# A change to a kernel

A Trainium2 kernel in raw Bass. Each change is traced through the code before it is run; then its result is given, and at the end why.

## The inputs

From the reference program:

~~~python
D_MODEL = 2048
BATCH = 1
SEQ = 1024
DEPTH = 1
DEC_BATCH = 8
DEC_SEQ = 16
PAST_LEN = 256
CHUNK = 64
Q_BLOCK = 128
D_ATTN = 1024
N_HEADS = 8
N_KV_HEADS = 2
HEAD_DIM = 128
KV_DIM = N_KV_HEADS * HEAD_DIM
N_IDX_HEADS = 16
IDX_DIM = 64
TOPK_MAX = 256
D_SSM = 1024
SSM_GROUP = 16
N_SSM_GROUPS = D_SSM // SSM_GROUP
SSM_STATE = 64
D_MIX = D_ATTN + D_SSM
RMS_EPS = 1e-6
IN_SIZES = (D_ATTN, KV_DIM, KV_DIM, N_IDX_HEADS * IDX_DIM, IDX_DIM, N_IDX_HEADS, D_ATTN, D_SSM, D_SSM)
IN_COLS = sum(IN_SIZES)
kernel_name = "hymba_dsa_s5_streaming_step"
_drawn_inputs = setup_inputs
def setup_inputs(seed: int = 0) -> dict:
    key = jax.random.key(seed)
    ks = jax.random.split(key, 32)
    f32 = jnp.float32
    def nrm(k, shape, sd):
        return sd * jax.random.normal(k, shape, f32)
    G, P, Cg = N_SSM_GROUPS, SSM_STATE, SSM_GROUP
    b_ada = jnp.concatenate([nrm(ks[20], (DEPTH, 2 * D_MODEL), 0.02),
                             1.0 + nrm(ks[21], (DEPTH, D_MODEL), 0.02)], axis=-1)
    return {
        "x_prompt": nrm(ks[0], (BATCH, SEQ, D_MODEL), 1.0),
        "x_sample": nrm(ks[1], (DEC_BATCH, DEC_SEQ, D_MODEL), 1.0),
        "c_prompt": nrm(ks[2], (BATCH, D_MODEL), 1.0),
        "c_sample": nrm(ks[3], (DEC_BATCH, D_MODEL), 1.0),
        "cache_k": nrm(ks[4], (DEPTH, DEC_BATCH, PAST_LEN, N_KV_HEADS, HEAD_DIM), 1.0),
        "cache_v": nrm(ks[5], (DEPTH, DEC_BATCH, PAST_LEN, N_KV_HEADS, HEAD_DIM), 1.0),
        "cache_idx_k": nrm(ks[6], (DEPTH, DEC_BATCH, PAST_LEN, IDX_DIM), 1.0),
        "state_ssm_re": nrm(ks[7], (DEPTH, DEC_BATCH, G, P), 0.1),
        "state_ssm_im": nrm(ks[8], (DEPTH, DEC_BATCH, G, P), 0.1),
        "w_ada": nrm(ks[9], (DEPTH, D_MODEL, 3 * D_MODEL), 0.1 * D_MODEL ** -0.5),
        "b_ada": b_ada,
        "g_pre": 1.0 + nrm(ks[10], (DEPTH, D_MODEL), 0.02),
        "g_post": 1.0 + nrm(ks[11], (DEPTH, D_MODEL), 0.02),
        "w_in": nrm(ks[12], (DEPTH, D_MODEL, IN_COLS), D_MODEL ** -0.5),
        "lambda_re": -0.5 + nrm(ks[13], (DEPTH, G, P), 0.01),
        "lambda_im": jnp.pi * jnp.arange(P, dtype=f32)[None, None, :] + nrm(ks[14], (DEPTH, G, P), 0.01),
        "log_dt": jax.random.uniform(ks[15], (DEPTH, G), f32, math.log(1e-3), math.log(1e-1)),
        "b_re": nrm(ks[16], (DEPTH, G, P, Cg), (0.5 / Cg) ** 0.5),
        "b_im": nrm(ks[17], (DEPTH, G, P, Cg), (0.5 / Cg) ** 0.5),
        "c_re": nrm(ks[18], (DEPTH, G, Cg, P), (0.5 / P) ** 0.5),
        "c_im": nrm(ks[19], (DEPTH, G, Cg, P), (0.5 / P) ** 0.5),
        "d_skip": nrm(ks[22], (DEPTH, D_SSM), 1.0),
        "w_glu": nrm(ks[23], (DEPTH, D_SSM, D_SSM), D_SSM ** -0.5),
        "b_glu": nrm(ks[24], (DEPTH, D_SSM), 0.01),
        "w_out": nrm(ks[25], (DEPTH, D_MIX, D_MODEL), D_MIX ** -0.5),
    }
def setup_inputs(seed=0):
    import zlib
    import numpy as np
    out = dict(_drawn_inputs(seed))
    spreads = {}
    factors = {'g_post': 4.104, 'lambda_re': 3.687, 'b_glu': 8.0}
    for name, (base, spread) in spreads.items():
        noise = np.random.default_rng([zlib.crc32(name.encode()), seed]).standard_normal(out[name].shape)
        drawn = base * np.exp(spread * noise) if base else spread * noise
        out[name] = __import__('jax').numpy.asarray(drawn.astype(out[name].dtype))
    for name, factor in factors.items():
        out[name] = (out[name] * factor).astype(out[name].dtype)
    return out
~~~

## The kernel

This version passes the check below. Parts that the changes do not touch are left out, as marked.

~~~python
from contextlib import ExitStack
import concourse.bass as bass
import concourse.mybir as mybir
from concourse.alu_op_type import AluOpType as ALU
ACT = mybir.ActivationFunctionType
AX_X = mybir.AxisListType.X
F32 = mybir.dt.float32
F32R = mybir.dt.float32r
BF16 = mybir.dt.bfloat16
I32 = mybir.dt.int32
P = 128
D_MODEL = 2048
KB = D_MODEL // P
SEQ = 1024
DEC_B, DEC_S, PAST = 8, 16, 256
TOK = SEQ + DEC_B * DEC_S
NT = TOK // P
TC, NTC = 384, 3
# ... lines 19 to 25 left out
GROUPS, CH, STATE = 64, 16, 64
PAIRS = GROUPS // 2
STEP = 8
NSTEP = TOK // STEP
PSTEP = SEQ // STEP
TAPS = 2 * STEP - 1
# ... lines 32 to 34 left out
PAIR_BATCH = 4
BATCHES = PAIRS // PAIR_BATCH
HALF = KB // 2
# ... lines 38 to 57 left out
def after(eng, signal, count):
    if not isinstance(count, int) or count > 0:
        eng.wait_ge(signal, count)
def prepare(nc, io, keep, scr):
    cT = keep["cT"]
    xT, shared, ident, vecT, mod = keep["xT"], keep["shared_base"], keep["ident"], keep["vecT"], keep["mod"]
    with ExitStack() as ctx:
        signals = cleared_after(nc, ctx)
        def sb(name, shape, dt=F32):
            return ctx.enter_context(nc.sbuf_tensor(name, shape, dt))
        def sem(name):
            return new_signal(nc, signals, name)
# ... lines 70 to 72 left out
        def at(name, shape, dt=F32):
# ... lines 74 to 104 left out
        taps = at("taps", [CH, 2 * PAIR_BATCH, TAPS, CH])
# ... lines 106 to 113 left out
        rows_in, s5_in, c_in = sem("rows_in"), sem("s5_in"), sem("c_in")
# ... lines 115 to 125 left out
        taps_ok, taps_out, p_out, q_out, tabs_out = sem("taps_ok"), sem("taps_out"), sem("p_out"), sem("q_out"), sem("tabs_out")
        skip_ok, bbar_ok, pow_ok = sem("skip_ok"), sem("bbar_ok"), sem("pow_ok")
        taps_zero, bslot_ok, w_step, passed = sem("taps_zero"), sem("bslot_ok"), sem("w_step"), sem("passed")
        block = ctx.enter_context(nc.Block())
# ... lines 130 to 255 left out
        def _(dve):
# ... lines 257 to 335 left out
            A = lambda i: ang[:, i]
# ... lines 337 to 442 left out
        def _(pe):
            M, TR = nc.tensor.matmul, nc.tensor.transpose
# ... lines 445 to 524 left out
SLICES = [(c, TC) for c in range(0, TOK, TC)]
# ... lines 526 to 530 left out
def project_in(nc, io, keep, scr):
    cT = keep["cT"]
    ident, mod, xT, maskb = keep["ident"], keep["mod"], keep["xT"], keep["maskb"]
    with ExitStack() as ctx:
        signals = cleared_after(nc, ctx)
        def sb(name, shape, dt=F32):
            return ctx.enter_context(nc.sbuf_tensor(name, shape, dt))
        def sem(name):
            return new_signal(nc, signals, name)
# ... lines 540 to 542 left out
        w_hi = sb("w_hi", [P, 2, HALF, P], F32R)
        w_lo = sb("w_lo", [P, 2, HALF, P], F32R)
# ... lines 545 to 553 left out
        ps_z = [ctx.enter_context(nc.psum_tensor(f"ps_z{i}", [P, 512], F32)) for i in range(NTC)]
# ... lines 555 to 558 left out
        w_hi_ok, w_lo_ok, w_used = [sem("w_hi0"), sem("w_hi1")], [sem("w_lo0"), sem("w_lo1")], sem("w_used")
        z_done, z_out = sem("z_done"), sem("z_out")
# ... lines 561 to 588 left out
        block = ctx.enter_context(nc.Block())
# ... lines 590 to 614 left out
        def _(act):
# ... lines 616 to 635 left out
            def block_(G, col, perm, m=P, next_m=P):
                high(1, G, m)
                if next_m:
                    high(0, G + 1, next_m)
                store(G, col, m, perm)
# ... lines 641 to 657 left out
            for k in range(KB):
                act.wait_ge(affine_ok, 2 * k + 2)
                nc.scalar.activation(h_hi[:, k], xT[:, k], ACT.Copy).then_inc(hi_ok, 1)
# ... lines 661 to 680 left out
        def _(dve):
            V = nc.vector
            def low(h, G, m=P):
                dve.wait_ge(w_hi_ok[h], G + 1)
                V.tensor_tensor(w_lo[:, h, :, 0:m], w_raw[:, h, :, 0:m], w_hi[:, h, :, 0:m].bitcast(F32),
                                ALU.subtract).then_inc(w_lo_ok[h], 1)
# ... lines 687 to 713 left out
            def rounds(tile, at, n):
                keys = width(tile)[0]
                for r in range(n):
                    dve.wait_ge(top, at + 2 * r)
                    dve.sem_inc(passed, 1)
                    V.max(top8[:], score[:, 0:keys]).then_inc(top, 1)
                    dve.wait_ge(top, at + 2 * r + 1)
                    dve.sem_inc(passed, 1)
                    V.match_replace(score[:, 0:keys], top8[:], score[:, 0:keys], CHOSEN).then_inc(top, 1)
            def block_(G, tile, at, m=P, next_m=P):
                low(1, G, m)
                if tile is not None:
                    rounds(tile, at, 4)
                if next_m:
                    low(0, G + 1, next_m)
                if tile is not None:
                    rounds(tile, at + 8, 4)
# ... lines 731 to 748 left out
            for (c0, n, perm, tile), g0 in zip(SEGMENTS, base_of):
# ... lines 750 to 768 left out
                at = P * (tile * (tile + 1) // 2)
# ... lines 770 to 773 left out
        def _(pe):
            M, TR = nc.tensor.matmul, nc.tensor.transpose
            def products(i, c, n, k, h, m):
                kk, cols, out = HALF * h + k, slice(c, c + n), ps_z[i][0:m, 0:n]
# ... lines 778 to 780 left out
            def block_(G, m=P):
                for h in range(2):
                    pe.wait_ge(w_lo_ok[h], G + 1)
                    for i, (c, n) in enumerate(SLICES):
                        if h == 0:
                            pe.wait_ge(z_read[i], G)
                        for k in range(HALF):
                            ins = products(i, c, n, k, h, m)
                        if h == 1:
                            ins.then_inc(z_done, 1)
                    if h == 0:
                        ins.then_inc(w_used, 1)
            def first_block():
                for h in range(2):
                    pe.wait_ge(w_lo_ok[h], 1)
                    for k in range(HALF):
                        pe.wait_ge(lo_ok, HALF * h + k + 1)
                        for i, (c, n) in enumerate(SLICES):
                            ins = products(i, c, n, k, h, P)
                            if h == 1 and k == HALF - 1:
                                ins.then_inc(z_done, 1)
                    if h == 0:
                        ins.then_inc(w_used, 1)
            def scores(tile):
# ... lines 805 to 812 left out
                for u, (hp, h2, c, w) in enumerate(units(tile), first_unit[tile]):
                    if u >= 4:
                        pe.wait_ge(s_relu, u - 3)
                    half = slice(64 * h2, 64 * h2 + 64)
                    ins = M(ps_s[u % 4][:, 0:w], iqT[half, hp, :], ikT[half, c:c + w], start=True, stop=True)
                    ins.then_inc(s_mm, 1)
            def gate_unit(U):
                pe.wait_ge(g_dma, U * 32 + 16)
                pe.sem_inc(passed, 1)
                for k in range(KB):
                    v = k % 4
                    ins = M(ps_w[32 * v:32 * v + 32, 0:GATE_COLS], cT[:, k, :], wg[:, k, :], start=k < 4, stop=k >= KB - 4)
                ins.then_inc(g_mm, 1)
            first_block()
            with pe.Fori(1, 8) as i:
                block_(i)
            block_(8, 80)
            for (c0, n, perm, tile), g0 in zip(SEGMENTS, base_of):
# ... lines 831 to 833 left out
                with pe.Fori(0, n) as i:
                    block_(i + g0)
                    if g0 != base_of[-1]:
                        gate_unit(i + (g0 - base_of[0]))
def scan_states(nc, io, out, keep, scr):
    tabs, ident = keep["s5_tabs"], keep["ident"]
    with ExitStack() as ctx:
        signals = cleared_after(nc, ctx)
        def sb(name, shape, dt=F32):
            return ctx.enter_context(nc.sbuf_tensor(name, shape, dt))
        def sem(name):
            return new_signal(nc, signals, name)
        uy = sb("uy", [P, GROUPS, NSTEP])
        p_in = sb("p_in", [P, PAIRS, 2, P])
        q_out = sb("q_out", [P, PAIRS, 2, P])
        toep = sb("toep", [P, GROUPS, P])
# ... lines 850 to 852 left out
        hist = sb("hist", [P, 2, 2, PAIR_BATCH, NSTEP])
        dec_b = sb("dec_b", [P, 2, 2, PAIR_BATCH, 2 * DEC_B])
        dec_t = sb("dec_t", [P, 4, PAIR_BATCH, DEC_B])
        state_rows = sb("state_rows", [P, 2, 2, P])
        h0 = sb("h0", [P, 2, DEC_B, PAIRS])
        last = sb("last", [P, 2, DEC_B + 1, PAIRS])
        ps_b = ctx.enter_context(nc.psum_tensor("ps_b", [P, 2, 2, 512], F32))
        ps_y = ctx.enter_context(nc.psum_tensor("ps_y", [P, 4, 512], F32))
        u_in, p_land, q_land, t_land, h0_in = (sem(n) for n in ("u_in", "p_land", "q_land", "t_land", "h0_in"))
        rot_dve, rot_pool, rot_ok = sem("rot_dve"), sem("rot_pool"), sem("rot_ok")
        b_mm, b_read, products, turned, scanned = (sem(n) for n in ("b_mm", "b_read", "products", "turned", "scanned"))
        backs, hist_ok, dec_copied, dec_ok, dec_step = (sem(n) for n in ("backs", "hist_ok", "dec_copied", "dec_ok", "dec_step"))
        y_mm, y_copied, y_out, zeroed, h0_T, h0_ok, stepped = (sem(n) for n in ("y_mm", "y_copied", "y_out", "zeroed", "h0_T", "h0_ok", "stepped"))
        last_T, last_copied, state_out = sem("last_T"), sem("last_copied"), sem("state_out")
        zt = scr["zt"]
        block = ctx.enter_context(nc.Block())
        DVE_PAIRS = 22
        def last_rows(ri):
# ... lines 871 to 887 stand in the diff
                for s in range(STEP):
                    sp.dma_start(scr["y"].rearrange("(g c) t -> c g t", c=CH)[:, g, s * NSTEP:s * NSTEP + NSTEP],
                                 uy[CH * s:CH * s + CH, g]).then_inc(y_out, 16)
            for ri, (name_d, name_p) in enumerate((("ssm_re_sample", "ssm_re_prompt"), ("ssm_im_sample", "ssm_im_prompt"))):
                sp.wait_ge(last_copied, 2)
                sp.dma_start(out[name_d][0].rearrange("(h b) (j g) p -> (b j) h (g p)", h=2, g=2), state_rows[:, ri]).then_inc(state_out, 16)
                sp.dma_start(out[name_p][0, 0].rearrange("(j g) p -> j (g p)", g=2), last_rows(ri)).then_inc(state_out, 16)
            sp.wait_ge(y_out, 16 * 2 * STEP)
            sp.wait_ge(state_out, 64)
        def rotations(E, eng, done, pairs, work):
# ... lines 898 to 903 left out
            r, i = rot[:, 0, pairs], rot[:, 1, pairs]
            n = pairs.stop - pairs.start
            step(E.memset(r[:, :, 0:1], 1.0))
            step(E.memset(i[:, :, 0:1], 0.0))
            step(E.tensor_copy(r[:, :, 1:2], tabs[:, 1, pairs].unsqueeze(2)))
            step(E.tensor_copy(i[:, :, 1:2], tabs[:, 2, pairs].unsqueeze(2)))
            m = 1
            while m < PSTEP:
                settle()
                if m > 1:
                    a, b = r[:, :, m // 2], i[:, :, m // 2]
                    t = [work[:, k, pairs, 0] for k in range(3)]
# ... lines 916 to 922 left out
                    lo, hi = slice(1, m), slice(m + 1, 2 * m)
                    er, ei = (x[:, :, m:m + 1].broadcast_to([P, n, m - 1]) for x in (r, i))
                    w0, w1 = work[:, 0, pairs, 0:m - 1], work[:, 1, pairs, 0:m - 1]
# ... lines 926 to 934 left out
        work = toep[:].rearrange("p g n -> p (g n)")[:, 0:3 * PAIRS * 64].rearrange("p (a j n) -> p a j n", a=3, j=PAIRS)
        @block.gpsimd
        def _(pool):
            G = nc.gpsimd
            rotations(G, pool, rot_pool, slice(DVE_PAIRS, PAIRS), work)
# ... lines 940 to 978 left out
        def _(act):
            for b in range(BATCHES):
                act.wait_ge(y_mm, b + 1)
                for e in range(2):
                    dst = uy[:, 8 * b + e:8 * b + 8:2].rearrange("p (a c) n -> p a c n", a=2)
                    src = ps_y[:, 2 * e:2 * e + 2, 0:2 * NSTEP].rearrange("p a (c n) -> p a c n", c=2)
                    nc.scalar.activation(dst, src, ACT.Copy).then_inc(y_copied, 1)
            act.wait_ge(last_T, 2)
            nc.scalar.activation(state_rows[:].rearrange("p r h q -> p (r h q)"), ps_y[:, 0], ACT.Copy).then_inc(last_copied, 1)
            nc.scalar.activation(part[0:PAIRS, 0:2, 0, :], ps_y[0:PAIRS, 1, 0:2 * P].rearrange("p (r q) -> p r q", r=2),
                                 ACT.Copy).then_inc(last_copied, 1)
        @block.vector
        def _(dve):
# ... lines 992 to 1000 left out
            for b in range(BATCHES):
# ... lines 1002 to 1027 left out
                for k, (e, x) in enumerate(((0, 0), (1, 1), (0, 1), (1, 0))):
# ... lines 1029 to 1037 left out
        def _(pe):
            M, TR = nc.tensor.matmul, nc.tensor.transpose
            pe.wait_ge(h0_in, 32)
# ... lines 1041 to 1044 left out
            def inputs(b):
                if b:
                    pe.wait_ge(b_read, b)
                for j in range(PAIR_BATCH):
                    pair = PAIR_BATCH * b + j
                    for ri in range(2):
                        for g in range(2):
                            ins = M(ps_b[64 * g:64 * g + 64, ri, j // 2, (j % 2) * NSTEP:(j % 2 + 1) * NSTEP],
                                    p_in[:, pair, ri, 64 * g:64 * g + 64], uy[:, 2 * pair + g, :], start=True, stop=True)
                ins.then_inc(b_mm, 1)
            def outputs(b):
# ... lines 1056 to 1058 left out
                for g in range(2):
                    for j in range(PAIR_BATCH):
                        group = 2 * (PAIR_BATCH * b + j) + g
                        M(bank(j, g), toep[:, group, :], uy[:, group, :], start=j % 2 == 0, stop=False)
                pe.wait_ge(hist_ok, b + 1)
                pe.wait_ge(dec_ok, b + 1)
                for j in range(PAIR_BATCH):
                    for ri in range(2):
                        for g in range(2):
                            half = slice(64 * g, 64 * g + 64)
                            ins = M(bank(j, g), q_out[half, PAIR_BATCH * b + j, ri, :], hist[half, b % 2, ri, j, :],
                                    start=False, stop=ri == 1 and j % 2 == 1)
                ins.then_inc(y_mm, 1)
            pe.wait_ge(p_land, 16)
# ... lines 1073 to 1083 stand in the diff
                for h in range(2):
                    ins = TR(ps_y[:, 0, (2 * ri + h) * P:(2 * ri + h + 1) * P],
                             last[:, ri, 4 * h:4 * h + 4].rearrange("p b j -> p (b j)"), ident[:])
            ins.then_inc(last_T, 1)
            for ri in range(2):
                ins = TR(ps_y[0:PAIRS, 1, ri * P:ri * P + P], last[:, ri, DEC_B, :], ident[:])
            ins.then_inc(last_T, 1)
def gate_states(nc, io, keep, scr):
    vecT, mix_hi, mix_lo = keep["vecT"], keep["ssm_hi"], keep["ssm_lo"]
    NB = 1024 // P
    QUART = NB // 2
    with ExitStack() as ctx:
        signals = cleared_after(nc, ctx)
        def sb(name, shape, dt=F32):
            return ctx.enter_context(nc.sbuf_tensor(name, shape, dt))
        def sem(name):
            return new_signal(nc, signals, name)
        v_hi, v_lo = sb("v_hi", [P, NB, TOK], F32R), sb("v_lo", [P, NB, TOK], F32R)
        y_in = sb("y_in", [P, 2, TOK])
        w_raw = sb("g_raw", [P, 2, QUART, P])
        w_hi, w_lo = sb("g_hi", [P, 2, QUART, P], F32R), sb("g_lo", [P, 2, QUART, P], F32R)
        zs = sb("zs", [P, TOK])
        s1, s2 = sb("s1", [P, TOK]), sb("s2", [P, TOK])
        ps_z = [ctx.enter_context(nc.psum_tensor(f"ps_g{i}", [P, 512], F32)) for i in range(NTC)]
        yl = [sem("yl0"), sem("yl1")]
        gelu_ok, v_hi_ok, v_lo_ok = sem("gelu_ok"), sem("v_hi_ok"), sem("v_lo_ok")
        w_in = [sem("gw_in0"), sem("gw_in1")]
        w_hi_ok, w_lo_ok = [sem("gw_hi0"), sem("gw_hi1")], [sem("gw_lo0"), sem("gw_lo1")]
        w_used, z_done, sig_ok, zs_in, zsig_ok = sem("gw_used"), sem("gz_done"), sem("sig_ok"), sem("zs_in"), sem("zsig_ok")
        v_sum, gated, gated_z, zgated, mixed, m_hi, passed = (sem(n) for n in ("v_sum", "gated", "gated_z", "zgated", "mixed", "m_hi", "passed_g"))
        wv = io["w_glu"][0].rearrange("(k p) n -> p k n", p=P)
        zt = scr["zt"]
        block = ctx.enter_context(nc.Block())
        @block.sync
        def _(sp):
            def load_w(i):
                for h in range(2):
                    sp.dma_start(w_raw[:, h], wv[:, QUART * h:QUART * h + QUART, bass.ds(i * P, P)]).then_inc(w_in[h], 16)
            for k in range(NB):
                if k >= 2:
                    sp.wait_ge(gelu_ok, k - 1)
                sp.dma_start(y_in[:, k % 2], scr["y"][k * P:k * P + P, :]).then_inc(yl[k % 2], 16)
                if k == 1:
                    load_w(0)
            sp.dma_start(zs[:], zt[ZS0:ZS0 + P, :]).then_inc(zs_in, 16)
            with sp.Fori(1, NB) as i:
                sp.wait_ge(zgated, i)
                sp.dma_start(zs[:], zt[bass.ds(i * P + ZS0, P), :]).then_inc(zs_in, 16)
        @block.scalar
        def _(act):
            A = nc.scalar.activation
            def load_w(i):
                for h in range(2):
                    act.wait_ge(w_lo_ok[h], i)
                    act.dma_start(w_raw[:, h], wv[:, QUART * h:QUART * h + QUART, bass.ds(i * P, P)]).then_inc(w_in[h], 16)
            def high(h, i):
                act.wait_ge(w_in[h], (i + 1) * 16)
                if h == 0:
                    after(act, w_used, i)
                else:
                    after(act, z_done, i * NTC)
                A(w_hi[:, h], w_raw[:, h], ACT.Copy).then_inc(w_hi_ok[h], 1)
            high(0, 0)
            high(1, 0)
            for k in range(NB):
                act.wait_ge(yl[k % 2], 16 * (k // 2 + 1))
                if k >= 2:
# ... lines 1151 to 1158 stand in the diff
                A(s2[:], zs[:], ACT.Sigmoid).then_inc(zsig_ok, 1)
                if not last:
                    load_w(i + 1)
                    high(0, i + 1)
                for t, (c, n) in enumerate(SLICES):
                    act.wait_ge(z_done, i * NTC + t + 1)
                    if t == 0:
                        after(act, gated, i)
                    act.sem_inc(passed, 1)
                    A(s1[:, c:c + n], ps_z[t][:, 0:n], ACT.Sigmoid, bias=bias(i)).then_inc(sig_ok, 1)
                if not last:
                    high(1, i + 1)
                act.wait_ge(mixed, i + 1)
                act.sem_inc(passed, 1)
                A(mix_hi[:, bass.ds(i, 1)].rearrange("p a t -> p (a t)"), s1[:], ACT.Copy).then_inc(m_hi, 1)
            def bias(i):
                return vecT[:, bass.ds(i + 64, 1)]
            act.wait_ge(v_lo_ok, NB)
            block_(0, False)
# ... lines 1178 to 1183 stand in the diff
            def low(h, i):
                dve.wait_ge(w_hi_ok[h], i + 1)
                V.tensor_tensor(w_lo[:, h], w_raw[:, h], w_hi[:, h].bitcast(F32), ALU.subtract).then_inc(w_lo_ok[h], 1)
            low(0, 0)
            low(1, 0)
            for k in range(NB):
                dve.wait_ge(v_hi_ok, k + 1)
                V.tensor_tensor(v_lo[:, k], (s1, s2)[k % 2][:], v_hi[:, k].bitcast(F32), ALU.subtract).then_inc(v_lo_ok, 1)
            def block_(i, last):
                row = lambda t: t[:, bass.ds(i, 1)].rearrange("p a t -> p (a t)")
                dve.wait_ge(zsig_ok, i + 1)
                V.tensor_tensor(zs[:], zs[:], s2[:], ALU.mult).then_inc(v_sum, 1)
                if not last:
                    low(0, i + 1)
                dve.wait_ge(v_sum, i * 2 + 1)
                V.tensor_tensor(s2[:], row(v_hi).bitcast(F32), row(v_lo).bitcast(F32), ALU.add).then_inc(v_sum, 1)
                dve.wait_ge(v_sum, i * 2 + 2)
                V.tensor_tensor(zs[:], s2[:], zs[:], ALU.mult).then_inc(gated_z, 1)
                dve.wait_ge(sig_ok, i * NTC + NTC)
                dve.wait_ge(gated_z, i + 1)
                V.tensor_tensor(s1[:], s1[:], zs[:], ALU.mult).then_inc(mixed, 1)
                dve.wait_ge(mixed, i + 1)
                dve.sem_inc(zgated, 1)
                if not last:
                    low(1, i + 1)
                dve.wait_ge(m_hi, i + 1)
                V.tensor_tensor(row(mix_lo), s1[:], row(mix_hi).bitcast(F32), ALU.subtract).then_inc(gated, 1)
            block_(0, False)
            with dve.Fori(1, NB - 1) as i:
                block_(i, False)
            block_(NB - 1, True)
        @block.tensor
        def _(pe):
            M = nc.tensor.matmul
            def block_(i):
                for h in range(2):
# ... lines 1220 to 1227 stand in the diff
                            M(o, w_hi[:, h, k], v_lo[:, kk, cols], start=False, stop=False)
                            ins = M(o, w_lo[:, h, k], v_hi[:, kk, cols], start=False, stop=kk == NB - 1)
                        if h == 1:
# ... lines 1231 to 1237 stand in the diff
    ident, kT, v_nat = keep["ident"], keep["kT"], keep["v_nat"]
    with ExitStack() as ctx:
        signals = cleared_after(nc, ctx)
        def sb(name, shape, dt=F32):
            return ctx.enter_context(nc.sbuf_tensor(name, shape, dt))
        def sem(name):
            return new_signal(nc, signals, name)
# ... lines 1245 to 1252 left out
        block = ctx.enter_context(nc.Block())
        W = KV_HEADS * HD
        def results(t):
            if t < NT - 1:
                rows_ = slice(t * P, t * P + P)
                return (out["k_prompt"][0, 0, rows_].rearrange("t h d -> t (h d)"),
                        out["v_prompt"][0, 0, rows_].rearrange("t h d -> t (h d)"), out["idx_k_prompt"][0, 0, rows_])
            return (out["k_sample"][0].rearrange("b t h d -> (b t) (h d)"),
                    out["v_sample"][0].rearrange("b t h d -> (b t) (h d)"),
                    out["idx_k_sample"][0].rearrange("b t d -> (b t) d"))
        @block.sync
        def _(sp):
            sp.dma_start(kT[:], scr["zt"][K0:V0].rearrange("(h d) t -> d h t", d=HD)).then_inc(kv_in, 16)
            sp.dma_start(vT[:], scr["zt"][V0:IQ0].rearrange("(h d) t -> d h t", d=HD)).then_inc(kv_in, 16)
            sp.dma_start(ikT[:], scr["zt"][IK0:IW0]).then_inc(kv_in, 16)
            for t in range(NT):
                k, v, ik = results(t)
                sp.wait_ge(kv_ok, t + 1)
                sp.wait_ge(ik_ok, t + 1)
                sp.dma_start(k, rows[:, t % 2, 0:W]).then_inc(kv_out[t % 2], 16)
                sp.dma_start(v, rows[:, t % 2, W:2 * W]).then_inc(kv_out[t % 2], 16)
                sp.dma_start(ik, ik_rows[:, t % 2]).then_inc(kv_out[t % 2], 16)
            sp.wait_ge(kv_out[0], 48 * ((NT + 1) // 2))
            sp.wait_ge(kv_out[1], 48 * (NT // 2))
        @block.scalar
        def _(act):
            for t in range(NT):
                act.wait_ge(kv_T, t + 1)
                if t >= 2:
                    act.wait_ge(kv_out[t % 2], 48 * (t // 2))
                    act.wait_ge(v_ok, t - 1)
                nc.scalar.activation(rows[:, t % 2], ps_kv[t % 2][:], ACT.Copy).then_inc(kv_ok, 1)
        @block.vector
        def _(dve):
            for t in range(NT):
                dve.wait_ge(kv_T, t + 1)
                if t >= 2:
                    dve.wait_ge(kv_out[t % 2], 48 * (t // 2))
                nc.vector.tensor_copy(ik_rows[:, t % 2], ps_ik[t % 2][:, 0:IDX_DIM]).then_inc(ik_ok, 1)
                if t < NT - 1:
                    dve.wait_ge(kv_ok, t + 1)
                    nc.vector.tensor_copy(v_nat[:, t], rows[:, t % 2, W:2 * W]).then_inc(v_ok, 1)
        @block.tensor
        def _(pe):
            pe.wait_ge(kv_in, 48)
            for t in range(NT):
                cols = slice(t * P, t * P + P)
                if t >= 2:
                    pe.wait_ge(kv_ok, t - 1)
                    pe.wait_ge(ik_ok, t - 1)
                nc.tensor.transpose(ps_ik[t % 2][:, 0:IDX_DIM], ikT[:, cols], ident[0:IDX_DIM, 0:IDX_DIM])
                for h in range(2 * KV_HEADS):
                    src = (kT if h < KV_HEADS else vT)[:, h % KV_HEADS, cols]
                    ins = nc.tensor.transpose(ps_kv[t % 2][:, h * HD:h * HD + HD], src, ident[:])
                ins.then_inc(kv_T, 1)
def attend_prompt(nc, io, keep, scr):
# ... lines 1309 to 1314 left out
    with ExitStack() as ctx:
        signals = cleared_after(nc, ctx)
        def sb(name, shape, dt=F32):
            return ctx.enter_context(nc.sbuf_tensor(name, shape, dt))
        def sem(name):
            return new_signal(nc, signals, name)
# ... lines 1321 to 1331 left out
        sig_ok, gate_ok, gate_used = sem("asig_ok"), sem("gate_ok"), sem("gate_used")
        logits_mm, logits_ok, bias_ok, exp_ok, recip_ok, probs_ok = (
            sem(n) for n in ("logits_mm", "logits_ok", "bias_ok", "exp_ok", "recip_ok", "probs_ok"))
        turned, turned_read, av_mm, att_ok, hi_ok, lo_ok = (
            sem(n) for n in ("p_turned", "p_turned_read", "av_mm", "att_ok", "att_hi_ok", "att_lo_ok"))
        zt = scr["zt"]
        banks = lambda t: (t + 4) // 4
        before = [sum(banks(t) for t, _ in units[:n]) for n in range(N + 1)]
        fills = [[sum(banks(t) > g for t, _ in units[:n]) for n in range(N + 1)] for g in range(2)]
        block = ctx.enter_context(nc.Block())
        @block.sync
        def _(sp):
            for t in range(TILES):
                if t >= 2:
                    sp.wait_ge(logits_mm, HEADS * (t - 1))
                cols = slice(t * P, t * P + P)
                sp.dma_start(q[:, t % 2], zt[Q0:K0, cols].rearrange("(h d) t -> d h t", d=HD)).then_inc(q_in[t % 2], 16)
                if t:
                    sp.wait_ge(gate_ok, t)
                sp.dma_start(za[:], zt[ZA0:U0, cols].rearrange("(h d) t -> d h t", d=HD)).then_inc(za_in, 16)
        @block.gpsimd
        def _(pool):
            for t in range(TILES):
                pool.wait_ge(sig_ok, t + 1)
                nc.gpsimd.tensor_tensor(gate[:], gate[:], za[:], ALU.mult).then_inc(gate_ok, 1)
        @block.scalar
        def _(act):
            A = nc.scalar.activation
# ... lines 1360 to 1365 left out
            def read_turned(n):
                t, h = units[n]
                if n >= 2:
                    act.wait_ge(av_mm, n - 1)
                for g in range(banks(t)):
                    act.wait_ge(turned, before[n] + g + 1)
                    k = min(4, t + 1 - 4 * g)
                    A(pT[:, n % 2, 4 * g:4 * g + k].rearrange("p b t -> p (b t)"), ps_t[g][:, 0:k * P],
                      ACT.Copy).then_inc(turned_read, 1)
            def high(n):
# ... lines 1376 to 1378 left out
                A(out_, att[:, n % 2].rearrange("p (n s) -> p n s", s=STEP), ACT.Copy).then_inc(hi_ok, 1)
            def sigmoid(t):
# ... lines 1381 to 1383 left out
                A(gate[:], za[:], ACT.Sigmoid).then_inc(sig_ok, 1)
# ... lines 1385 to 1396 left out
        def _(dve):
            V = nc.vector
            def logits(n):
                t, h = units[n]
                keys, at = (t + 1) * P, P * (t * (t + 1) // 2)
# ... lines 1402 to 1417 left out
            def gate_it(n):
                t, h = units[n]
                dve.wait_ge(av_mm, n + 1)
# ... lines 1421 to 1440 left out
        def _(pe):
            M, TR = nc.tensor.matmul, nc.tensor.transpose
# ... lines 1443 to 1462 left out
            def values(n):
# ... lines 1464 to 1470 left out
                ins.then_inc(av_mm, 1)
# ... lines 1472 to 1480 left out
def attend_samples(nc, io, out, keep, scr):
# ... lines 1482 to 1485 left out
    BLK = PAST // P
    W = KV_HEADS * HD
    with ExitStack() as ctx:
        signals = cleared_after(nc, ctx)
        def sb(name, shape, dt=F32):
            return ctx.enter_context(nc.sbuf_tensor(name, shape, dt))
        def sem(name):
            return new_signal(nc, signals, name)
# ... lines 1494 to 1509 left out
        k_rows, v_rows = sb("k_cached", [P, 2, BLK, W]), sb("v_cached", [P, 2, BLK, W])
        v_new = sb("v_new", [DEC_S, 2, W])
# ... lines 1512 to 1522 left out
        ik_in, k_in, v_in = ([sem(f"{n}{i}") for i in range(2)] for n in ("ikc_in", "kc_in", "vc_in"))
# ... lines 1524 to 1526 left out
        sig_ok, gate_ok = sem("sig_s"), sem("gate_s_ok")
        k_T, k_ok, l_mm, max_ok, bias_ok, exp_ok, recip_ok, probs_ok = (
            sem(n) for n in ("ks_T", "ks_ok", "ls_mm", "max_s", "bias_s", "exp_s", "recip_s", "probs_s_ok"))
        p_T, pT_ok, av_mm, att_ok, hi_ok, lo_ok = (sem(n) for n in ("ps_T", "pTs_ok", "avs_mm", "atts_ok", "his_ok", "los_ok"))
        zt = scr["zt"]
        block = ctx.enter_context(nc.Block())
        @block.sync
        def _(sp):
            def cached_idx(b):
                if b >= 2:
                    sp.wait_ge(ik_T, b - 1)
# ... lines 1538 to 1552 stand in the diff
                sp.dma_start(ik_new[64 * half:64 * half + 64, :], zt[IK0:IW0, SEQ:TOK]).then_inc(once_in, 16)
            src = zt[IW0:IW0 + IDX_HEADS, SEQ:TOK].rearrange("(a h) (b t) -> h b a t", h=2, b=DEC_B)
# ... lines 1555 to 1569 stand in the diff
            def idx_keys(b):
                s = b % 2
                act.wait_ge(ik_T, b + 1)
                if b >= 2:
                    act.wait_ge(s_mm, 2 * b - 2)
                if b == 0:
                    act.wait_ge(once_in, 16 * 3)
                A(ikT[:, s, 0:PAST], ps_k[s][:, 0:PAST], ACT.Copy).then_inc(ik_ok, 1)
                A(ikT[:, s, PAST:DEC_KEYS], ik_new[:, DEC_S * b:DEC_S * b + DEC_S], ACT.Copy).then_inc(ik_ok, 1)
            def keys(b):
# ... lines 1580 to 1583 left out
                A(kT_s[:, s, :, 0:PAST], ps_k[s][:].rearrange("p (h n) -> p h n", h=KV_HEADS), ACT.Copy).then_inc(k_ok, 1)
                A(kT_s[:, s, :, PAST:DEC_KEYS], kT[:, :, SEQ + DEC_S * b:SEQ + DEC_S * b + DEC_S], ACT.Copy).then_inc(k_ok, 1)
            def exponentials(b):
# ... lines 1587 to 1590 left out
                A(probs[:, s], ps_a[s][:, 0:DEC_KEYS], ACT.Exp, bias=stat[:, 1, s:s + 1], scale=SCALE,
                  accum_out=stat[:, 2, s:s + 1]).then_inc(exp_ok, 1)
            def turned(b):
                s = b % 2
                act.wait_ge(p_T, b + 1)
                if b >= 2:
                    act.wait_ge(av_mm, b - 1)
                A(pT[:, s, 0:BLK].rearrange("p n t -> p (n t)"), ps_p[:, 0:BLK * P], ACT.Copy).then_inc(pT_ok, 1)
                A(pT[0:DEC_S, s, BLK], ps_p[0:DEC_S, BLK * P:BLK * P + P], ACT.Copy).then_inc(pT_ok, 1)
            def high(b):
                act.wait_ge(att_ok, b + 1)
                view = mix_hi[:].rearrange("p h (s n) -> p h s n", s=STEP)[:, :, :, PSTEP + 2 * b:PSTEP + 2 * b + 2]
                A(view, att[:, b % 2].rearrange("p (h c s) -> p h s c", h=HEADS, c=2), ACT.Copy).then_inc(hi_ok, 1)
# ... lines 1604 to 1606 left out
            A(gate[:], za[:], ACT.Sigmoid).then_inc(sig_ok, 1)
# ... lines 1608 to 1617 left out
        @block.gpsimd
        def _(pool):
            for n, to in enumerate((iq, q)):
                pool.wait_ge(once_in, 16 * (5 if n else 3))
                nc.gpsimd.tensor_copy(to[:].rearrange("p b (h t) -> p h b t", t=DEC_S),
# ... lines 1623 to 1628 stand in the diff
            V.memset(pick[:], 0.0).then_inc(once_ok, 1)
            dve.wait_ge(once_ok, 1)
            V.tensor_reduce(pick[:, 112:128], ident[:].rearrange("p (h t) -> p t h", t=DEC_S), AX_X, ALU.add).then_inc(once_ok, 1)
            V.tensor_copy(spread[:], bc(ident[:].rearrange("p (b t) -> p b t", t=DEC_S), 2, HEADS)).then_inc(once_ok, 1)
            V.memset(score[:, DEC_KEYS:DEC_KEYS + 8], DUMMY).then_inc(once_ok, 1)
# ... lines 1634 to 1670 left out
            def gate_it(b):
                s = b % 2
                dve.wait_ge(av_mm, b + 1)
# ... lines 1674 to 1678 left out
            def low(b):
                dve.wait_ge(hi_ok, b + 1)
                view = lambda m: m[:].rearrange("p h (s n) -> p h s n", s=STEP)[:, :, :, PSTEP + 2 * b:PSTEP + 2 * b + 2]
# ... lines 1682 to 1693 left out
        def _(pe):
            M, TR = nc.tensor.matmul, nc.tensor.transpose
# ... lines 1696 to 1764 left out
            def values(b):
                s = b % 2
                pe.wait_ge(pT_ok, 2 * b + 2)
                pe.wait_ge(v_in[s], 32 * (b // 2 + 1))
# ... lines 1769 to 1776 left out
                ins.then_inc(av_mm, 1)
# ... lines 1778 to 1789 left out
OC = 512
# ... lines 1791 to 1793 left out
def gate_rows(nc, io, keep, scr):
    ident, gpost, sel = keep["ident"], keep["gpost"], keep["sel"]
    with ExitStack() as ctx:
        signals = cleared_after(nc, ctx)
        def sb(name, shape, dt=F32):
            return ctx.enter_context(nc.sbuf_tensor(name, shape, dt))
        def sem(name):
            return new_signal(nc, signals, name)
        HALF_D = D_MODEL // 2
# ... lines 1803 to 1808 left out
        ps_g = [ctx.enter_context(nc.psum_tensor(f"ps_gate{i}", [P, 512], F32)) for i in range(NOC)]
        zero_ok, rows_in, parts_in, twice_ok, ones_ok = (sem(n) for n in ("zero_ok", "g_rows_in", "parts_in", "twice_ok", "ones_ok"))
        g_mm, g_step, sel_step = sem("gate_mm"), sem("gate_step"), sem("sel_step")
        block = ctx.enter_context(nc.Block())
        @block.sync
        def _(sp):
            sp.dma_start(parts[:], scr["gate_dram"]).then_inc(parts_in, 16)
            sp.wait_ge(zero_ok, 2)
            for r in range(4):
                cols = slice(HALF_D * (r // 2), HALF_D * (r // 2) + HALF_D)
                bsrc = io["b_ada"][0:1, 2 * D_MODEL:3 * D_MODEL][:, cols]
                sp.dma_start(bias[32 * r:32 * r + COND, :], bsrc.broadcast_to([COND, HALF_D])).then_inc(rows_in, 16)
                sp.dma_start(post[32 * r:32 * r + COND, :], io["g_post"][:, cols].broadcast_to([COND, HALF_D])).then_inc(rows_in, 16)
        @block.gpsimd
        def _(pool):
            G = nc.gpsimd
            G.memset(ones[:], 0.0).then_inc(sel_step, 1)
            pool.wait_ge(sel_step, 1)
            n = 1
            for base in range(0, P, 32):
                for at in (0, ROWS):
                    G.memset(ones[base:base + 1, at:at + PSTEP], 1.0).then_inc(sel_step, 1)
                    n += 1
            for first in (-2, -1):
                pool.wait_ge(sel_step, n)
                for base in range(0, P, 32):
                    part = ones[base:base + COND, PSTEP:ROWS]
                    G.affine_select(out=part, in_=part, compare_op=ALU.not_equal, fill=1.0, base=first,
                                    pattern=[[-1, ROWS - PSTEP]], channel_multiplier=2).then_inc(sel_step, 1)
                    n += 1
            pool.wait_ge(sel_step, n)
            G.tensor_copy(sel[:], ones[:]).then_inc(ones_ok, 1)
        @block.vector
        def _(dve):
# ... lines 1843 to 1853 left out
            for c in range(NOC):
                rows = slice(64 * (c // 2), 64 * (c // 2) + 64)
                cols = slice(OC * (c % 2), OC * (c % 2) + OC)
# ... lines 1857 to 1868 left out
        def _(pe):
            pe.wait_ge(parts_in, 16)
            pe.wait_ge(twice_ok, 2)
            for c in range(NOC):
                rows = slice(64 * (c // 2), 64 * (c // 2) + 64)
                nc.tensor.matmul(ps_g[c][rows, :], twice[:].rearrange("p a c -> p (a c)"), parts[:, OC * c:OC * c + OC],
                                 start=True, stop=True).then_inc(g_mm, 1)
def project_out(nc, io, out, keep, scr):
    gpost, sel = keep["gpost"], keep["sel"]
    MIX_HI, MIX_LO = (keep["attn_hi"], keep["ssm_hi"]), (keep["attn_lo"], keep["ssm_lo"])
    NB = KB // 2
    with ExitStack() as ctx:
        signals = cleared_after(nc, ctx)
        def sb(name, shape, dt=F32):
            return ctx.enter_context(nc.sbuf_tensor(name, shape, dt))
        def sem(name):
            return new_signal(nc, signals, name)
# ... lines 1886 to 1889 left out
        w_hi, w_lo = sb("o_hi", [P, 2, OC], F32R), sb("o_lo", [P, 2, OC], F32R)
# ... lines 1891 to 1894 left out
        ps_g = [ctx.enter_context(nc.psum_tensor(f"ps_gt{i}", [P, 512], F32)) for i in range(2)]
        w_in, x_in = [sem("ow_in0"), sem("ow_in1")], [sem("x_add0"), sem("x_add1")]
        w_hi_ok, w_lo_ok, w_used = sem("ow_hi"), sem("ow_lo"), sem("ow_used")
# ... lines 1898 to 1902 left out
        block = ctx.enter_context(nc.Block())
# ... lines 1904 to 1919 left out
        before = (0, len(finals[0]))
# ... lines 1921 to 1977 left out
        def _(pool):
            for g in range(2):
                for f, (i, q) in enumerate(finals[g]):
                    n = before[g] + f
                    if g and n % 2:
                        continue
                    part = rows[i][:, OC * q:OC * q + OC]
                    pool.wait_ge(x_in[n % 2], x_landed(g, f))
                    pool.wait_ge(scaled, n + 1)
                    nc.gpsimd.tensor_tensor(part, part, xs[:, n % 2], ALU.add).then_inc(y_ok[n % 2], 1)
        @block.scalar
        def _(act):
            A = nc.scalar.activation
# ... lines 1991 to 2076 left out
        def _(pe):
            M = nc.tensor.matmul
# ... lines 2079 to 2087 left out
            def body(g, c):
                t0, tiles = GROUP_TILES[g]
                for kb in range(KB):
                    hi, lo = MIX_HI[kb // NB], MIX_LO[kb // NB]
                    pe.wait_ge(w_lo_ok, c * KB + (g * PIECES + kb + 1))
                    for i in range(tiles):
# ... lines 2094 to 2097 left out
                        cols = slice(P * (t0 + i), P * (t0 + i) + P)
# ... lines 2099 to 2121 left out
def hybrid_layer(nc, io, out):
    scr = {name: nc.dram_tensor(name, shape, F32, kind="Internal").ap() for name, shape in (
        ("zt", [COLS, TOK]), ("s5_in", [P, PAIRS, 2, P]), ("s5_out", [P, PAIRS, 2, P]),
        ("taps", [GROUPS, CH, TAPS * CH]), ("y", [1024, TOK]), ("gate_dram", [P, D_MODEL]))}
    with ExitStack() as ctx:
        def sb(name, shape, dt=F32):
            return ctx.enter_context(nc.sbuf_tensor(name, shape, dt))
# ... lines 2129 to 2134 left out
        with ExitStack() as early:
# ... lines 2136 to 2139 left out
            early.enter_context(nc.sbuf_tensor("beside_xT", [P, KB, TOK], F32))
# ... lines 2141 to 2162 left out
    arrays, io = {}, {}
# ... lines 2164 to 2166 left out
        io[name] = nc.dram_tensor(f"in_{name}", a.shape, mybir.dt.from_np(a.dtype), kind="ExternalInput").ap()
# ... lines 2168 to 2171 left out
~~~

## The check

Each version is built for the chip and then run in the instruction-level simulator with its race detector on. The run must end, and the outputs must be finite and agree with the reference within bounds. A version can fail by a data race, a semaphore race, a deadlock, NaN or inf, wrong values, a read of memory that it has not written, or a refusal by the build. The simulator fills memory that was never written with NaN and refuses most reads of bytes that still belong to an earlier tile.

## Change 1, to the kernel above

~~~diff
--- before.py
+++ after.py
@@ -871,17 +871,24 @@
             return part[0:PAIRS, ri, 0, :]
         @block.sync
         def _(sp):
-            sp.dma_start(p_in[:], scr["s5_in"]).then_inc(p_land, 16)
+            def quarter(q):
+                pairs, groups = slice(8 * q, 8 * q + 8), slice(16 * q, 16 * q + 16)
+                if q:
+                    sp.dma_start(p_in[:, pairs], scr["s5_in"][:, pairs]).then_inc(p_land, 16)
+                sp.dma_start(q_out[:, pairs], scr["s5_out"][:, pairs]).then_inc(q_land, 16)
+                for s in range(STEP):
+                    at = CH * (STEP - 1 - s)
+                    sp.dma_start(toep[CH * s:CH * s + CH, groups],
+                                 scr["taps"][groups, :, at:at + P].rearrange("g c t -> c g t")).then_inc(t_land, 16)
+            sp.dma_start(p_in[:, 0:8], scr["s5_in"][:, 0:8]).then_inc(p_land, 16)
             for s in range(STEP):
                 sp.dma_start(uy[CH * s:CH * s + CH],
                              zt[U0:U0 + 1024, s * NSTEP:s * NSTEP + NSTEP].rearrange("(g c) n -> c g n", c=CH)).then_inc(u_in, 16)
             for ri, name in enumerate(("state_ssm_re", "state_ssm_im")):
                 sp.dma_start(state_rows[:, ri], io[name][0].rearrange("(h b) (j g) p -> (b j) h (g p)", h=2, g=2)).then_inc(h0_in, 16)
-            sp.dma_start(q_out[:], scr["s5_out"]).then_inc(q_land, 16)
             sp.wait_ge(rot_ok, 2)
-            for s in range(STEP):
-                at = CH * (STEP - 1 - s)
-                sp.dma_start(toep[CH * s:CH * s + CH], scr["taps"][:, :, at:at + P].rearrange("g c t -> c g t")).then_inc(t_land, 16)
+            for q in range(4):
+                quarter(q)
             for half in range(2):
                 sp.wait_ge(y_copied, 2 * (BATCHES // 2) * (half + 1))
                 g = slice(32 * half, 32 * half + 32)
@@ -1073,11 +1080,12 @@
             pe.wait_ge(u_in, 16 * STEP)
             pe.wait_ge(h0_ok, 4)
             inputs(0)
-            pe.wait_ge(t_land, 16 * STEP)
-            pe.wait_ge(q_land, 16)
             for b in range(BATCHES):
                 if b + 1 < BATCHES:
+                    pe.wait_ge(p_land, 16 * ((b + 1) // 2 + 1))
                     inputs(b + 1)
+                pe.wait_ge(t_land, 16 * STEP * (b // 2 + 1))
+                pe.wait_ge(q_land, 16 * (b // 2 + 1))
                 outputs(b)
             pe.wait_ge(y_copied, 2 * BATCHES)
             for ri in range(2):
@@ -1151,8 +1159,6 @@
                     act.wait_ge(v_lo_ok, k - 1)
                 g = (s1, s2)[k % 2]
                 A(g[:], y_in[:, k % 2], ACT.Gelu_apprx_tanh).then_inc(gelu_ok, 1)
-                act.wait_ge(gelu_ok, k + 1)
-                A(v_hi[:, k], g[:], ACT.Copy).then_inc(v_hi_ok, 1)
             def block_(i, last):
                 act.wait_ge(zs_in, i * 16 + 16)
                 after(act, zgated, i)
@@ -1178,6 +1184,11 @@
             with act.Fori(1, NB - 1) as i:
                 block_(i, False)
             block_(NB - 1, True)
+        @block.gpsimd
+        def _(pool):
+            for k in range(NB):
+                pool.wait_ge(gelu_ok, k + 1)
+                nc.gpsimd.tensor_copy(v_hi[:, k], (s1, s2)[k % 2][:]).then_inc(v_hi_ok, 1)
         @block.vector
         def _(dve):
             V = nc.vector
@@ -1220,8 +1231,7 @@
                     pe.wait_ge(w_lo_ok[h], i + 1)
                     for t, (c, n) in enumerate(SLICES):
                         if h == 0:
-                            pe.wait_ge(v_lo_ok, NB)
-                            after(pe, sig_ok, i * NTC)
+                            pe.wait_ge(sig_ok, i * NTC)
                         for k in range(QUART):
                             kk, cols, o = QUART * h + k, slice(c, c + n), ps_z[t][:, 0:n]
                             M(o, w_hi[:, h, k], v_hi[:, kk, cols], start=kk == 0, stop=False)
@@ -1231,7 +1241,22 @@
                             ins.then_inc(z_done, 1)
                     if h == 0:
                         ins.then_inc(w_used, 1)
-            block_(0)
+            def first_block():
+                for h in range(2):
+                    pe.wait_ge(w_lo_ok[h], 1)
+                    for k in range(QUART):
+                        kk = QUART * h + k
+                        pe.wait_ge(v_lo_ok, kk + 1)
+                        for t, (c, n) in enumerate(SLICES):
+                            cols, o = slice(c, c + n), ps_z[t][:, 0:n]
+                            M(o, w_hi[:, h, k], v_hi[:, kk, cols], start=kk == 0, stop=False)
+                            M(o, w_hi[:, h, k], v_lo[:, kk, cols], start=False, stop=False)
+                            ins = M(o, w_lo[:, h, k], v_hi[:, kk, cols], start=False, stop=kk == NB - 1)
+                            if kk == NB - 1:
+                                ins.then_inc(z_done, 1)
+                    if h == 0:
+                        ins.then_inc(w_used, 1)
+            first_block()
             with pe.Fori(1, NB) as i:
                 block_(i)
 def natural_keys(nc, io, out, keep, scr):
@@ -1538,15 +1563,11 @@
                 src = io["cache_idx_k"][0, b].rearrange("(n p) d -> p n d", p=P)
                 for twice in range(2):
                     sp.dma_start(ik_rows[:, b % 2, :, twice], src).then_inc(ik_in[b % 2], 16)
-            def cached_kv(b):
+            def cached_keys(b):
                 s = b % 2
                 if b >= 2:
                     sp.wait_ge(k_T, b - 1)
                 sp.dma_start(k_rows[:, s], io["cache_k"][0, b].rearrange("(n p) h d -> p n (h d)", p=P)).then_inc(k_in[s], 16)
-                if b >= 2:
-                    sp.wait_ge(av_mm, b - 1)
-                sp.dma_start(v_rows[:, s], io["cache_v"][0, b].rearrange("(n p) h d -> p n (h d)", p=P)).then_inc(v_in[s], 16)
-                sp.dma_start(v_new[:, s], out["v_sample"][0, b].rearrange("t h d -> t (h d)")).then_inc(v_in[s], 16)
             cached_idx(0)
             sp.dma_start(stage[:], zt[IQ0:IK0, SEQ:TOK].rearrange("(a q) t -> q a t", q=P)).then_inc(once_in, 16)
             for half in range(2):
@@ -1555,15 +1576,15 @@
             for h2 in range(2):
                 sp.dma_start(w_rows[DEC_B * h2:DEC_B * h2 + DEC_B], src[h2]).then_inc(w_in_, 16)
             cached_idx(1)
-            cached_kv(0)
-            cached_kv(1)
+            cached_keys(0)
+            cached_keys(1)
             sp.wait_ge(q_ok, 1)
             sp.dma_start(stage[:], zt[Q0:K0, SEQ:TOK].rearrange("(h d) t -> d h t", d=HD)).then_inc(once_in, 16)
             sp.dma_start(za[:], zt[ZA0:U0, SEQ:TOK].rearrange("(h d) t -> d h t", d=HD)).then_inc(once_in, 16)
             for b in range(2, DEC_B):
                 cached_idx(b)
             for b in range(2, DEC_B):
-                cached_kv(b)
+                cached_keys(b)
         @block.scalar
         def _(act):
             A = nc.scalar.activation
@@ -1623,6 +1644,12 @@
                                       stage[:].rearrange("p h (b t) -> p h b t", t=DEC_S)).then_inc(q_ok, 1)
             pool.wait_ge(sig_ok, 1)
             nc.gpsimd.tensor_tensor(gate[:], gate[:], za[:], ALU.mult).then_inc(gate_ok, 1)
+            for b in range(DEC_B):
+                s = b % 2
+                if b >= 2:
+                    pool.wait_ge(av_mm, b - 1)
+                pool.dma_start(v_rows[:, s], io["cache_v"][0, b].rearrange("(n p) h d -> p n (h d)", p=P)).then_inc(v_in[s], 16)
+                pool.dma_start(v_new[:, s], out["v_sample"][0, b].rearrange("t h d -> t (h d)")).then_inc(v_in[s], 16)
         @block.vector
         def _(dve):
             V = nc.vector
~~~

### Trace

1. The hunks, in the diff's order.
 - `scan_states`, sync: `p_in`, `q_out` and `toep` arrive in four quarters of 8 pairs / 16 groups. Semaphores `p_land`, `q_land`, `t_land`. `q_out` now follows the `rot_ok` wait.
 - `scan_states`, PE: staged waits on those three semaphores replace whole-load waits.
 - `gate_states`, ACT: the copy to `v_hi` and its `gelu_ok` wait are removed.
 - `gate_states`, Pool: a new block with `tensor_copy` into `v_hi`, increment `v_hi_ok`.
 - `gate_states`, PE `block_`: the `v_lo_ok` wait is dropped and `after(...)` becomes a plain wait. A new `first_block` is ordered by k, over `ps_z[0..2]`.
 - `attend_samples`, sync: `cached_kv` becomes `cached_keys`. The loads of `v_rows`/`v_new` move to the Pool queue (`v_in`, `av_mm`).

2. Quarter shapes. For q = 0 the slices are pairs 0:8 and groups 0:16; for q = 3 they are 24:32 and 48:64, so 32 pairs and 64 groups are covered once. `p_in[:, 0:8]` is issued ahead, and `if q:` keeps quarter 0 from being loaded again. For `toep`, s = 0 gives at = 112 and s = 7 gives at = 0, a width of 128 out of 15*16 = 240, as before. Source view "g c t -> c g t" gives [16, 16, 128], matching the destination [16 partitions, 16 groups, 128]. Shapes close.

3. Which quarter does batch b use? PAIR_BATCH is 4, so batch b uses pairs 4b..4b+3 and groups 8b..8b+7, quarter b // 2. `inputs(b + 1)` needs quarter (b+1)//2, and the wait is 16*((b+1)//2 + 1): b = 0 gives 16, b = 1 gives 32, b = 6 gives 64. `outputs(b)` waits `t_land` 128*(b//2+1) and `q_land` 16*(b//2+1): b = 0 gives 128 and 16, b = 7 gives 512 and 64. Totals issued: `p_land` 4*16 = 64, `q_land` 64, `t_land` 4*8*16 = 512. Every count can be reached; the thresholds name the intended quarter if DMAs finish in issue order.

4. Do the DMAs finish in that order? The issue loop is

 `for q in range(4): quarter(q)`

 with no wait inside `quarter`. After `rot_ok` reaches 2, three `p_in` DMAs, four `q_out` DMAs and 32 `toep` DMAs go out on SP with nothing to hold quarter 1 until quarter 0 has landed. The Trainium skill's DMA page says that completion is not FIFO per issuing engine, and that when DMAs in flight share one semaphore, a wait for an intermediate multiple of 16 can pass before the earlier DMA has fully landed, since the later DMA's early increments fill the count. It asks for one semaphore per slot in flight.

5. That rule applied to `q_land`, b = 0. PE waits `q_land >= 16`. Quarters 0, 1, 2 and 3 of `q_out` may all be in flight. Quarter 0 may have 15 increments while quarter 1 has supplied one: the count is 16, and `outputs(0)` reads `q_out[half, 0..3]` with one engine's share of quarter 0 not landed. For b = 2 the wait is 32, and quarters 2 and 3 can supply part of it. Only the last wait, 64, names all increments.

6. The same for `t_land`. At b = 0 the wait is 128 = 8 DMAs. Quarter 1's eight `toep` DMAs add to the same semaphore with nothing between. The wait can be met with early increments of quarter 1's loads in place of some of quarter 0's, so `M(bank(j, g), toep[:, group, :], ...)` may read partitions not yet written. Before the change the wait was for all eight DMAs and no more were ever issued on `t_land`, so one set of increments could meet it.

7. The same for `p_land`. The first wait is the kept `pe.wait_ge(p_land, 16)`. Quarter 1's `p_in` DMA is held by `sp.wait_ge(rot_ok, 2)`. Does `rot_ok` imply that quarter 0's load landed? The printed rotations read `tabs`, `rot` and `work`, not `p_in`; the lines that raise `rot_ok` are left out. In any case `p_land >= 32` at b = 1 has quarters 1, 2 and 3 outstanding together, so it is met by different sets of increments. Does PE hold SP back somewhere? Between the quarters SP waits on nothing, and the next SP wait is on `y_copied`, after all quarters. The suspicion stands.

8. Is a shared counter like this used elsewhere in the passing code? `once_in` is waited at 48 and 80, but its last two DMAs follow `sp.wait_ge(q_ok, 1)`, and `q_ok` comes from a Pool copy that itself waited for 48. `zs_in` is gated by `zgated`. `kv_out`, `k_in` and `w_in` are pairs, one per slot. So those counters have one set of increments per threshold, unlike the new ones.

9. Aliases in `scan_states`: `work` is a view of `toep`, and all `toep` loads stay after `rot_ok`. `q_out` moving later only delays its write. No new fault here.

10. `gate_states`, Pool. It waits `gelu_ok >= k + 1`, copies `(s1, s2)[k % 2]` into `v_hi[:, k]`. Both are SBUF, legal for Pool; a F32R output of a copy keeps the dtype the ACT copy wrote. Overwrite of `g` at k = 2: the visible `act.wait_ge(v_lo_ok, k - 1)` under `if k >= 2` needs `v_lo_ok >= 1`, and DVE raised that after `v_hi_ok >= 1`, so Pool's read of `s1` at k = 0 is finished. At k = 7 it needs 6, which covers k = 5. After the loop ACT waits `v_lo_ok >= NB` before `block_(0, False)` writes `s2`. Closed.

11. `first_block`. At kk = 0 it waits `v_lo_ok >= 1`; at kk = 7, 8. DVE's `v_lo` k follows `v_hi` k, so both operands have landed. Three banks hold three open groups, each started once at kk == 0; no bank shares two groups. `z_done` rises three times at kk = 7, in t order, matching ACT's `i * NTC + t + 1`. `w_used` rises once after h = 0. Later blocks start at i = 1 and wait `sig_ok >= 3 * i`, so PSUM has been read; `v_lo_ok` 8 was already passed. Closed.

12. ACT `high(0, 1)` waits `w_used >= 1`, `high(1, 1)` waits `z_done >= 3`; both come from `first_block`, which needs only `w_lo_ok[0..1] >= 1` and `v_lo_ok`. No cycle.

13. `attend_samples`, Pool. For b >= 2 it waits `av_mm >= b - 1`, so batch b - 2 has been consumed from slot s. PE consumed it after `v_in[s] >= 32 * (b // 2 + 1)` for that batch, so both of the slot's earlier DMAs landed before new ones raise `v_in[s]`: b = 2 goes 32 to 64. This one is properly gated. Pool first waits `sig_ok >= 1`; the Sigmoid stands ahead of the ACT work left out after it, and its `za` load follows `q_ok`, which Pool has already given. Plain same-dtype copies are legal on the Pool queue. Closed on the printed lines.

14. Weighing. The certain structural fault is in `scan_states`: `p_land`, `q_land` and `t_land` are each waited at intermediate values while several DMAs on that semaphore are in flight, so different increments can meet those waits. Any stale read of `toep` or `q_out` would be a consequence of the same missing order. `gate_states` and `attend_samples` hold. The forecast is that the race detector reports a semaphore race at these PE waits.

Verdict before the run: it fails with a semaphore race (chance of passing: 7 in 100).

### Result

The version failed with a semaphore race.

~~~text
SemaphoreRace: PE (I-7552) waits for semaphore $103 t_land >= 128, which can be met by SP (I-6734) (incremented it to 16), SP (I-6735) (incremented it to 32), SP (I-6736) (incremented it to 48), SP (I-6737) (incremented it to 64), SP (I-6738) (incremented it to 80), SP (I-6739) (incremented it to 96), SP (I-6740) (incremented it to 112), SP (I-6741) (incremented it to 128) and also by SP (I-6744) (incremented it to 144), SP (I-6745) (incremented it to 160), SP (I-6746) (incremented it to 176), SP (I-6747) (incremented it to 192), SP (I-6748) (incremented it to 208), SP (I-6749) (incremented it to 224), SP (I-6750) (incremented it to 240), SP (I-6751) (incremented it to 256): on hardware the wait may pass after either.
~~~

## Trying a fix

Step 6 found it: `t_land >= 128` at I-7552 is met by quarter 0's I-6734 to I-6741 or helped by quarter 1's I-6744 to I-6751. `p_land` and `q_land` repeat the slip (steps 5, 7). Each quarter needs its own semaphore; no SP wait is then needed.

~~~diff
--- before.py
+++ after.py
@@ -859,5 +859,6 @@
         ps_b = ctx.enter_context(nc.psum_tensor("ps_b", [P, 2, 2, 512], F32))
         ps_y = ctx.enter_context(nc.psum_tensor("ps_y", [P, 4, 512], F32))
-        u_in, p_land, q_land, t_land, h0_in = (sem(n) for n in ("u_in", "p_land", "q_land", "t_land", "h0_in"))
+        u_in, h0_in = sem("u_in"), sem("h0_in")
+        p_land, q_land, t_land = ([sem(f"{n}{i}") for i in range(4)] for n in ("p_land", "q_land", "t_land"))
         rot_dve, rot_pool, rot_ok = sem("rot_dve"), sem("rot_pool"), sem("rot_ok")
         b_mm, b_read, products, turned, scanned = (sem(n) for n in ("b_mm", "b_read", "products", "turned", "scanned"))
@@ -875,11 +876,11 @@
                 pairs, groups = slice(8 * q, 8 * q + 8), slice(16 * q, 16 * q + 16)
                 if q:
-                    sp.dma_start(p_in[:, pairs], scr["s5_in"][:, pairs]).then_inc(p_land, 16)
-                sp.dma_start(q_out[:, pairs], scr["s5_out"][:, pairs]).then_inc(q_land, 16)
+                    sp.dma_start(p_in[:, pairs], scr["s5_in"][:, pairs]).then_inc(p_land[q], 16)
+                sp.dma_start(q_out[:, pairs], scr["s5_out"][:, pairs]).then_inc(q_land[q], 16)
                 for s in range(STEP):
                     at = CH * (STEP - 1 - s)
                     sp.dma_start(toep[CH * s:CH * s + CH, groups],
-                                 scr["taps"][groups, :, at:at + P].rearrange("g c t -> c g t")).then_inc(t_land, 16)
-            sp.dma_start(p_in[:, 0:8], scr["s5_in"][:, 0:8]).then_inc(p_land, 16)
+                                 scr["taps"][groups, :, at:at + P].rearrange("g c t -> c g t")).then_inc(t_land[q], 16)
+            sp.dma_start(p_in[:, 0:8], scr["s5_in"][:, 0:8]).then_inc(p_land[0], 16)
             for s in range(STEP):
                 sp.dma_start(uy[CH * s:CH * s + CH],
@@ -1077,5 +1078,5 @@
                                     start=False, stop=ri == 1 and j % 2 == 1)
                 ins.then_inc(y_mm, 1)
-            pe.wait_ge(p_land, 16)
+            pe.wait_ge(p_land[0], 16)
             pe.wait_ge(u_in, 16 * STEP)
             pe.wait_ge(h0_ok, 4)
@@ -1083,8 +1084,8 @@
             for b in range(BATCHES):
                 if b + 1 < BATCHES:
-                    pe.wait_ge(p_land, 16 * ((b + 1) // 2 + 1))
+                    pe.wait_ge(p_land[(b + 1) // 2], 16)
                     inputs(b + 1)
-                pe.wait_ge(t_land, 16 * STEP * (b // 2 + 1))
-                pe.wait_ge(q_land, 16 * (b // 2 + 1))
+                pe.wait_ge(t_land[b // 2], 16 * STEP)
+                pe.wait_ge(q_land[b // 2], 16)
                 outputs(b)
             pe.wait_ge(y_copied, 2 * BATCHES)
~~~

Each wait now names the whole count of its own semaphore: 16 for one `p_in` or `q_out` load, 128 for eight `toep` loads, so no other quarter can meet it. Nine more semaphores are taken, and a left-out use of an old name would break the build; both look unlikely. The larger risk is a second fault in the untested parts, such as the Pool copy's F32R rounding into `v_hi` or the moved `v_rows` loads. Chance of passing: 80 in 100.

The patched version passed the check.

The pass confirms that one semaphore per quarter closes the race in `scan_states`, and it shows no second fault in the Pool copy into `v_hi` or the moved `v_rows` loads; the patched version was not run on a chip. The patch keeps all four quarters in flight; its cost is nine more semaphores. The `p_land` and `q_land` splits had no run of their own.

## Why change 1 failed

The deciding rule is in the message and in the Trainium skill's DMA page: DMA completion is not FIFO per issuing engine, and DMAs in flight that share a semaphore can fill each other's count. Before the change each of the three semaphores served one load or one set of eight, waited for at its total.

A chip could give wrong values too: the same page records stale reads on trn2 from this pattern. The failing version was not run on a chip.

The trace in hindsight. Steps 4 and 6 decided it, and both hold. The message does not name `q_land` or `p_land`; by the same arithmetic the waits on `q_land` below 64 and those on `p_land` at 32 and 48 have the same fault, and the patched version splits them too. Step 7 left open, on omitted lines, whether `rot_ok` orders the second `p_in` load after the first; the pass does not settle that, because with a semaphore per quarter the question no longer arises. Step 13 leaned on the unseen order around the Sigmoid, and the patched version's pass showed no fault there.

To carry over. When one bulk load is split into pieces that are waited for separately, check whether the pieces share a semaphore while in flight: a wait below the total names a piece only where every increment that it does not count is ordered after the wait, or after the increments that it counted.
